# A change to a kernel

A Trainium2 kernel in raw Bass. Each change is traced through the code before it is run; then its result is given, and at the end why.

## The inputs

From the reference program:

~~~python
D_MODEL = 1024
BATCH = 1
SEQ = 2048
DEPTH = 1
CHUNK = 64
PLE_DIM = 256
CONV_DIM = 512
CONV_WIDTH = 31
N_HEADS = 8
N_KV_HEADS = 2
HEAD_DIM = 64
ATTN_DIM = N_HEADS * HEAD_DIM
KV_DIM = N_KV_HEADS * HEAD_DIM
GROUP = N_HEADS // N_KV_HEADS
WINDOW = 128
WINDOW_CHUNKS = WINDOW // CHUNK
ROPE_THETA = 10000.0
D_FF = 2816
FFN_CONV_WIDTH = 3
N_BRANCHES = 2
EPS = 1e-6
IN_DIM = 2 * CONV_DIM + ATTN_DIM + 2 * KV_DIM + N_BRANCHES * D_MODEL
kernel_name = "hybrid_conformer_swa_sink_gated_block"
_drawn_inputs = setup_inputs
def setup_inputs(seed: int = 0) -> dict:
    key = jax.random.key(seed)
    ks = jax.random.split(key, 24)
    L, D = DEPTH, D_MODEL
    gain = lambda k, n: 1.0 + _normal(k, (L, n), 0.05)
    return {
        "x": _normal(ks[0], (BATCH, SEQ, D), 1.0),
        "p": _normal(ks[1], (DEPTH, BATCH, SEQ, PLE_DIM), 1.0),
        "positions": (jnp.arange(SEQ, dtype=jnp.int32)[None, :]
                      + jax.random.randint(ks[2], (BATCH, 1), 0, 1024, dtype=jnp.int32)),
        "g_pre_mix": gain(ks[3], D),
        "w_in": _normal(ks[4], (L, D, IN_DIM), D ** -0.5),
        "conv_dw_w": _normal(ks[5], (L, CONV_WIDTH, CONV_DIM), CONV_WIDTH ** -0.5),
        "conv_dw_b": _normal(ks[6], (L, CONV_DIM), 0.02),
        "conv_ln_g": gain(ks[7], CONV_DIM),
        "conv_ln_b": _normal(ks[8], (L, CONV_DIM), 0.02),
        "w_conv_out": _normal(ks[9], (L, CONV_DIM, D), CONV_DIM ** -0.5),
        "attn_sinks": _normal(ks[10], (L, N_HEADS), 1.0),
        "w_attn_out": _normal(ks[11], (L, ATTN_DIM, D), ATTN_DIM ** -0.5),
        "w_out": _normal(ks[12], (L, D, D), D ** -0.5),
        "g_post_mix": gain(ks[13], D),
        "g_pre_ffn": gain(ks[14], D),
        "w_up": _normal(ks[15], (L, D, 2 * D_FF), D ** -0.5),
        "ffn_dw_w": _normal(ks[16], (L, FFN_CONV_WIDTH, D_FF), FFN_CONV_WIDTH ** -0.5),
        "ffn_dw_b": _normal(ks[17], (L, D_FF), 0.02),
        "w_down": _normal(ks[18], (L, D_FF, D), D_FF ** -0.5),
        "g_post_ffn": gain(ks[19], D),
        "w_ple": _normal(ks[20], (L, PLE_DIM, D), PLE_DIM ** -0.5),
        "w_ple_gate": _normal(ks[21], (L, D, D), D ** -0.5),
    }
def setup_inputs(seed=0):
    import zlib
    import numpy as np
    out = dict(_drawn_inputs(seed))
    spreads = {}
    factors = {'conv_ln_b': 3.695, 'attn_sinks': 8.0, 'ffn_dw_b': 5.066}
    for name, (base, spread) in spreads.items():
        noise = np.random.default_rng([zlib.crc32(name.encode()), seed]).standard_normal(out[name].shape)
        drawn = base * np.exp(spread * noise) if base else spread * noise
        out[name] = __import__('jax').numpy.asarray(drawn.astype(out[name].dtype))
    for name, factor in factors.items():
        out[name] = (out[name] * factor).astype(out[name].dtype)
    return out
~~~

## The kernel

This version passes the check below. Parts that the changes do not touch are left out, as marked.

~~~python
from contextlib import ExitStack
import numpy as np
import concourse.bass as bass
from concourse import mybir
F32 = mybir.dt.float32
F32R = mybir.dt.float32r
I32 = mybir.dt.int32
ALU = mybir.AluOpType
ACT = mybir.ActivationFunctionType
AX = mybir.AxisListType
ds = bass.ds
P = 128
D = 1024
SEQ = 2048
T = 512
CHUNKS = SEQ // T
TT = T // P
KD_ = D // P
CONV = 512
NC = CONV // P
# ... lines 21 to 23 left out
HD = 64
PAIRS = HEADS // 2
CH = 64
# ... lines 27 to 29 left out
FB = (0, 8, 16, NF)
FN = 8
PLE = 256
NP = PLE // P
EPS = 1e-6
SCALE = HD ** -0.5
SLOTS = 3
B_GLU = 0
B_QKV = B_GLU + 2 * NC
B_GA = B_QKV + PAIRS + 2
B_MRG = B_GA + KD_
B_WO = B_MRG + 2 * KD_
# ... lines 42 to 48 left out
B_WP = _at
B_PG = B_WP + NP * KD_ // 8
NB = B_PG + KD_
assert NB == 122
GB_BLOCK = [B_MRG + i for i in (0, 1, 3, 5, 8, 9, 12, 13)]
AT_BLOCK = [B_MRG + i for i in (2, 6, 10, 14)]
CV_BLOCK = [B_MRG + i for i in (4, 7, 11, 15)]
FIRST_MERGE = [b for i in range(4) for b in (GB_BLOCK[2 * i], GB_BLOCK[2 * i + 1], AT_BLOCK[i])] + CV_BLOCK
def block_order():
    order = [(0, b) for b in range(B_GLU, B_GA)]
    for c in range(CHUNKS):
# ... lines 60 to 65 stand in the diff
            ahead = 2 if q < 2 else 0
            order += [(c, b) for b in range(B_UP[q] + (2 if q else 0), B_DN[q])]
            order += [(c, B_DN[q] + FN + b) for b in range(ahead)]
            if c + 1 < CHUNKS and q == 2:
                order.append((c + 1, B_QKV))
# ... lines 71 to 77 stand in the diff
FRESH = []
LOADED = []
STORED = []
# ... lines 81 to 92 left out
COLS = {}
# ... lines 94 to 100 left out
X, LN, POST, PRE, PF = range(5)
def norm_order():
    order = [(X, 0), (LN, 0)]
    for c in range(CHUNKS):
        if c + 1 < CHUNKS:
            order.append((X, c + 1))
        order += [(POST, c), (PRE, c)]
        if c + 1 < CHUNKS:
            order.append((LN, c + 1))
# ... lines 110 to 115 stand in the diff
    SQ_AT[_key] = _count
    _count += NC if _key[0] == LN else KD_
TWO_PI = 2 * np.pi
# ... lines 119 to 123 left out
def build_kernel(nc, x, p, positions, weights, columns, identity, split_weights, out):
    with ExitStack() as ctx:
# ... lines 126 to 131 left out
        def sb(name, shape, dt, at=None):
            n = 4 * int(np.prod(shape[1:]))
            return nc.alloc_sbuf_tensor_at(name, shape, dt, offset=region(n) if at is None else at)
        K = 1024
        w_hi = sb("w_hi", [P, SLOTS, 8, P], F32R)
        at = region(SLOTS * 4 * K)
# ... lines 138 to 141 left out
        at = region(32 * K)
        ca_hi = sb("ca_hi", [P, KD_, T], F32R, at)
        ca_lo = sb("ca_lo", [P, KD_, T], F32R, at + 16 * K)
        f_hi = sb("f_hi", [P, FN, T], F32R, at)
        f_lo = sb("f_lo", [P, FN, T], F32R, at + 16 * K)
        ple_first = sb("ple_first", [P, 6, T], F32, at + 16 * K)
        ple_rest = sb("ple_rest", [P, 2, T], F32, at + 8 * K)
        at = region(32 * K)
        y_hi = sb("y_hi", [P, KD_, T], F32R, at)
        y_lo = sb("y_lo", [P, KD_, T], F32R, at + 16 * K)
        h = sb("h", [P, KD_, T], F32)
        at = region(16 * K)
        gate_a = sb("gate_a", [P, KD_, T], F32, at)
        acc = sb("acc", [P, KD_, T], F32, at)
        at = region(4 * (NC * (HALO + T) + NC * T))
# ... lines 157 to 167 left out
        at = region(2 * K)
        v_feat = sb("v_feat", [P, T], F32, at)
        r_last = sb("r_last", [P, T], F32, at)
        at = region(8 * K)
# ... lines 172 to 176 left out
        at = region(4 * K)
# ... lines 178 to 180 left out
        at = region(4 * K)
# ... lines 182 to 187 left out
        at = region(4 * K)
# ... lines 189 to 192 left out
        at = region(6 * K)
# ... lines 194 to 196 left out
        at = region(4 * K)
# ... lines 198 to 200 left out
        p_feat = sb("p_feat", [P, NP, T], F32, at)
        u_tmp = sb("u_tmp", [P, 2, T], F32, at)
        ssum = sb("ssum", [P, T], F32)
        sq = sb("sq", [P, 2, T], F32)
        r_row = sb("r_row", [P, T], F32)
        ident = sb("ident", [P, P], F32)
# ... lines 207 to 212 stand in the diff
        s_sink = sb("s_sink", [P, 2 * PAIRS], F32)
        s_sinke = sb("s_sinke", [P, 2, PAIRS], F32)
        s_den = sb("s_den", [P, 2, PAIRS], F32)
        s_rec = sb("s_rec", [P, 2, PAIRS], F32)
        ps = ctx.enter_context(nc.psum_tensor("ps", [P, 8, T], F32))
        BC = 7
# ... lines 219 to 223 left out
        GA_BANK = 2
# ... lines 225 to 227 left out
        WO_BANK = 0, 2, 6, 7, 1, 3, 4, 5
# ... lines 229 to 231 left out
        def column(name, i=0):
            first, n = COLS[name]
            return col[:, first + i:first + i + 1]
        def column_range(name):
            first, n = COLS[name]
# ... lines 237 to 250 left out
        def qk_bank(c, j):
            return (1, 3, 0, 2, 4)[j] if c else (0, 2, 1, 3, 4)[j]
# ... lines 253 to 259 stand in the diff
            return B_DN[q] + ((FB[q + 1] - FB[q]) * (j + 1) - 1) // 8
        def up_done(t, half):
            return up_block(1) + 1 if t < 2 else up_block(t) + half
        const_loaded, xh_loaded, pos_loaded, p_loaded, out_stored = map(
            sem, ("const_loaded", "xh_loaded", "pos_loaded", "p_loaded", "out_stored"))
        x_loaded = [sem(f"x_loaded_{t}") for t in range(TT)]
# ... lines 266 to 272 left out
        row_root, row_square, row_step, bc_ready = map(sem, ("row_root", "row_square", "row_step", "bc_ready"))
        sq_ready, ss_added, ss_zeroed, ssum_done = map(sem, ("sq_ready", "ss_added", "ss_zeroed", "ssum_done"))
# ... lines 275 to 278 left out
        qk_done, sm_step, sm_ready, exp_done, pn_step, pn_ready, t_done, pt_ready, \
            pv_done, ao_hi, ao_lo, gate_a_ready = map(sem, (
                "qk_done", "sm_step", "sm_ready", "exp_done", "pn_step", "pn_ready",
                "t_done", "pt_ready", "pv_done", "ao_hi", "ao_lo", "gate_a_ready"))
        ln_summed, mean_ready, ln_centred, ln_scaled, silu_ready, c_hi, c_lo = map(
            sem, ("ln_summed", "mean_ready", "ln_centred", "ln_scaled", "silu_ready", "c_hi", "c_lo"))
        gate_b_ready, part_a_ready, merged, yt_ready, y_hi_ready, y_lo_ready, y2_out = map(
            sem, ("gate_b_ready", "part_a_ready", "merged", "yt_ready", "y_hi_ready", "y_lo_ready", "y2_out"))
        mid_step, h_mid, u2_ready, u2_hi, u2_lo = map(sem, ("mid_step", "h_mid", "u2_ready", "u2_hi", "u2_lo"))
# ... lines 288 to 291 left out
        dn_first, dn_acc, dn_tile, p_hi, p_lo = map(
            sem, ("dn_first", "dn_acc", "dn_tile", "p_hi", "p_lo"))
        h3_step, h3_mid, h3_hi, h3_lo, ple_done, ple_out, ple_sig, ple_mul, out_ready = map(
            sem, ("h3_step", "h3_mid", "h3_hi", "h3_lo", "ple_done", "ple_out", "ple_sig", "ple_mul", "out_ready"))
# ... lines 296 to 298 left out
        def _(sp):
            sp.dma_start(col[:, :], columns).then_inc(const_loaded, 16)
            sp.dma_start(ident[:, :], identity).then_inc(const_loaded, 16)
            def load_x(c, k):
                sp.dma_start(x_in[:, 2 * k:2 * k + 2], x[c, :, 2 * k:2 * k + 2]).then_inc(x_loaded[k], 16)
            def load_h(c, k):
                sp.dma_start(h[:, 2 * k:2 * k + 2], x[c, :, 2 * k:2 * k + 2]).then_inc(xh_loaded, 16)
            def load_positions(c):
                sp.dma_start(pos_i[:, :], positions[0:1, ds(c * T, T)].broadcast_to([P, T])).then_inc(pos_loaded, 16)
            def load_block(n):
                b = ORDER[n][1]
                slot = n % SLOTS
                if n >= SLOTS:
                    sp.wait_ge(block_done, n - SLOTS + 1)
                    if FRESH[n - SLOTS]:
                        sp.wait_ge(w_stored[slot], STORED[n - SLOTS])
                if FRESH[n]:
                    sp.dma_start(w_stage[:, slot].rearrange("p k n -> p (k n)"), weights[b]).then_inc(w_loaded[slot], 16)
# ... lines 317 to 321 left out
            def store_block(n):
                b = ORDER[n][1]
                slot = n % SLOTS
                sp.wait_ge(w_lo_ready, FRESH[n])
# ... lines 326 to 332 left out
            for n in range(len(ORDER)):
# ... lines 334 to 336 left out
                rows_with = (CV_BLOCK[2], CV_BLOCK[3], B_WO, B_WO + 1) if c == 0 else range(B_MRG + 9, B_MRG + 9 + TT)
                if c + 1 < CHUNKS and b in rows_with:
                    sp.wait_ge(silu_ready, (c + 1) * NC)
                    load_x(c + 1, rows_with.index(b))
                if 0 <= n - PLACE[0, B_WO + KD_ - 1] < TT:
                    sp.wait_ge(y_lo_ready, KD_)
                    load_h(0, n - PLACE[0, B_WO + KD_ - 1])
# ... lines 344 to 349 stand in the diff
                    if c + 1 < CHUNKS:
                        load_positions(c + 1)
                load_block(n)
        @block.gpsimd
        def _(pool):
            for n in range(len(ORDER)):
                if FRESH[n]:
# ... lines 357 to 360 left out
                    for k in range(0, 8, 2):
                        last = nc.gpsimd.tensor_tensor(w_lo[:, slot, k:k + 2], w_stage[:, slot, k:k + 2],
# ... lines 363 to 365 left out
        def _(act):
            copy = nc.scalar.activation
            act.wait_ge(const_loaded, 32)
            act.wait_ge(setup, SETUPS)
            def done(c, b):
                act.wait_ge(block_done, PLACE[c, b] + 1)
            def square(kind, c, j, src, slot):
                q = SQ_AT[kind, c] + j
                act.wait_ge(ss_added, q + 1)
                copy(sq[:, slot], src, ACT.Square).then_inc(sq_ready, 1)
            def sum_root(kind, c, count):
                act.wait_ge(ssum_done, SUM_AT[kind, c] + 1)
                copy(r_row[:, :], ps[:, XS if kind == X else BC], ACT.Abs_reciprocal_sqrt, bias=column("eps"),
                     scale=1.0 / count).then_inc(row_root, 1)
                act.wait_ge(row_root, SUM_AT[kind, c] + 1)
                copy(sq[:, 0], r_row[:, :], ACT.Square).then_inc(row_square, 1)
# ... lines 382 to 386 left out
            def u_tile(c, f):
# ... lines 388 to 390 left out
                copy(u_hi[:, f], u_tmp[:, f % 2], ACT.Copy).then_inc(u_hi_ready, 1)
            def glu_gate(c, j):
# ... lines 393 to 395 left out
                copy(glu_sg[:, j % 2], ps[:, GLU_BANK[j][1]], ACT.Sigmoid).then_inc(glu_sig, 1)
            def sines(c):
                act.wait_ge(trig_ready, c * 2 + 1)
                copy(sin_t[:, :], trig[:, 0], ACT.Sin, scale=column("sin_sign")).then_inc(trig_done, 1)
                act.wait_ge(trig_ready, c * 2 + 2)
                copy(cos_t[:, :], trig[:, 1], ACT.Sin).then_inc(trig_done, 1)
# ... lines 402 to 409 left out
            def value_out(c):
                done(c, B_QKV + PAIRS + 1)
                copy(v_feat[:, :], ps[:, V_BANK], ACT.Copy).then_inc(v_out, 1)
            def value_rows(c):
# ... lines 414 to 416 left out
                copy(v_odd[:, :, :], v_new, ACT.Copy).then_inc(v_step, 1)
                act.wait_ge(v_step, c + 1)
                copy(v_even[0:CH, 0:TT], v_new[0:CH], ACT.Copy)
                copy(v_even[CH:P, 1:TT + 1], v_new[CH:P], ACT.Copy).then_inc(v_ready, 1)
            def attend_exp(c, i):
                for s in range(2):
                    act.wait_ge(sm_ready, c * SUB // 2 + i + 1)
                    for a in range(PAIRS):
                        copy(prob[:, s, a], ps[:, SC + a // 2, ds(2 * P * s + P * (a % 2), P)], ACT.Exp, bias=s_neg[:, 4 * (a // 2) + 2 * s + a % 2:][:, 0:1],
                             scale=SCALE, accum_out=s_den[:, s, a:a + 1])
                    copy(s_sinke[:, s].rearrange("p (g b) -> p g b", g=2),
                         s_sink[:, :].rearrange("p (g s b) -> p g s b", g=2, s=2)[:, :, s], ACT.Exp).then_inc(exp_done, 1)
# ... lines 429 to 444 stand in the diff
                    ao = four(ps[:, PV + s, 0:PAIRS * CH])
                    copy(ca_hi[:, NC:, now], ao, ACT.Copy).then_inc(ao_hi, 1)
# ... lines 447 to 451 left out
            def gate_b_tile(c, j):
# ... lines 453 to 455 left out
                copy(gate_b[:, j % 2], ps[:, GB_BANK[j % 2]], ACT.Sigmoid).then_inc(gate_b_ready, 1)
# ... lines 457 to 460 left out
            def silu(c, first, end):
                for j in range(first, end):
                    act.wait_ge(ln_scaled, c * NC + j + 1)
                    if j >= 2:
                        act.wait_ge(c_lo, c * NC + j - 1)
                    copy(silu_c[:, j % 2], conv_acc[:, j], ACT.Silu, bias=column("ln_b", j)).then_inc(silu_ready, 1)
                    act.wait_ge(silu_ready, c * NC + j + 1)
                    copy(ca_hi[:, j], silu_c[:, j % 2], ACT.Copy).then_inc(c_hi, 1)
            def merge_y(c, i):
# ... lines 470 to 478 stand in the diff
                square(PRE, c, j, h[:, j], j % 2)
            def u2_tile(c, j):
                act.wait_ge(u2_ready, c * KD_ + j + 1)
                copy(y_hi[:, j], u2_tmp[:, j % 2], ACT.Copy).then_inc(u2_hi, 1)
            def h_split(c, j):
                act.wait_ge(h_mid, c * KD_ + j + 1)
                copy(y_hi[:, j], h[:, j], ACT.Identity, bias=0.0, scale=column("g_pre_ffn", j)).then_inc(u2_hi, 1)
            def up(c, t):
# ... lines 487 to 491 left out
                copy(g_conv[:, t % 2], ps[:, up_bank(t)[0]], ACT.Identity, bias=column("ffn_b", t),
                     scale=column("ffn_w", 3 * t + 2)).then_inc(tap0_ready, 1)
                act.wait_ge(conv3_done, 2 * item)
                copy(g_act[:, t % 2], g_conv[:, t % 2], ACT.Gelu_apprx_tanh).then_inc(gelu_ready, 1)
            def up_round(c, t):
# ... lines 497 to 499 left out
                copy(f_hi[:, t % 8], f_tmp[:, t % 2], ACT.Copy).then_inc(f_hi_ready, 1)
            def first_down(c):
                for j in range(KD_):
                    done(c, dn_done(0, j))
                    copy(acc[:, j], ps[:, dn_bank(0, j)], ACT.Copy).then_inc(dn_first, 1)
            def h3_tile(c, j):
                act.wait_ge(h3_mid, c * KD_ + j + 1)
                copy(y_hi[:, j], h[:, j], ACT.Copy).then_inc(h3_hi, 1)
            def ple_evict(c, j):
                if j % 4 == 3:
                    done(c, B_WP + j // 4)
                else:
                    act.wait_ge(ple_done, c * 6 + j // 4 * 3 + j % 4 + 1)
                copy(ple_tile(c, j), ps[:, ple_bank(c, j)], ACT.Copy).then_inc(ple_out, 1)
            def ple_gate(c, j):
                done(c, B_PG + max(j, 3))
                if j >= 2:
                    act.wait_ge(ple_mul, c * KD_ + j - 1)
                copy(ple_sg[:, j % 2], ps[:, PG_BANK[j]], ACT.Sigmoid).then_inc(ple_sig, 1)
# ... lines 519 to 529 left out
            for c in range(CHUNKS):
# ... lines 531 to 542 left out
                for i in range(KD_ // 2):
                    if c:
                        gate_b_tile(c, 2 * i)
                        gate_b_tile(c, 2 * i + 1)
# ... lines 547 to 557 stand in the diff
                    for j in range(5):
                        mid_square(c, j)
                    glu_gate(c + 1, 1)
                    for j in range(5, KD_):
                        mid_square(c, j)
                    sum_root(PRE, c, D)
                    glu_gate(c + 1, 2)
                    for j in range(KD_):
# ... lines 566 to 573 stand in the diff
                    up(c, t)
                    up_round(c, t)
                up(c, FB[1])
# ... lines 577 to 585 left out
                    centred_squares(c + 1, 0, NC)
                up_round(c, FB[2])
                for t in range(FB[2] + 1, FB[3]):
# ... lines 589 to 605 stand in the diff
                    rope_swap(c + 1, 1)
                    h3_tile(c, 0)
                    for j in range(1, PAIRS - 1):
                        h3_tile(c, 2 * j - 1)
                        h3_tile(c, 2 * j)
# ... lines 611 to 614 left out
                    ple_evict(c, 1)
                    h3_tile(c, 6)
                    ple_evict(c, 2)
                    ple_evict(c, 3)
                    h3_tile(c, 7)
                    value_out(c + 1)
                    for j in range(4, KD_):
# ... lines 622 to 633 stand in the diff
                    silu(c + 1, 0, NC)
                for j in range(4, KD_):
                    ple_gate(c, j)
# ... lines 637 to 641 left out
            act.wait_ge(out_stored, CHUNKS * 16 * KD_)
        @block.tensor
        def _(pe):
# ... lines 645 to 657 left out
            def full_block(c, b, bank, hi, lo, between=None):
                ready(c, b)
                for k in range(8):
                    if k == 4 and between is not None:
                        between()
                    last = product(ps[:, bank], c, b, k, hi[:, k], lo[:, k], k == 0, k == 7)
                last.then_inc(block_done, 1)
            def by_tile(c, b, banks, hi, lo, hi_there, lo_there, count, between=None):
                n = len(banks)
                for k in range(8):
# ... lines 668 to 671 left out
                    slot, first = PLACE[c, b + k * n // 8] % SLOTS, k * n % 8
                    pe.wait_ge(hi_there, count + k + 1)
# ... lines 674 to 676 left out
                    pe.wait_ge(lo_there, count + k + 1)
                    for o in range(n):
                        last = nc.tensor.matmul(ps[:, banks[o]], w_hi[:, slot, first + o], lo[:, k], start=False,
                                                stop=(k == 7))
                    if (k + 1) * n % 8 == 0:
                        last.then_inc(block_done, 1)
            def token_sums(kind, c):
# ... lines 684 to 689 stand in the diff
                by_tile(c, B_GLU + 2 * j, GLU_BANK[j], u_hi, u_lo, u_hi_ready, u_lo_ready, c * KD_, between)
            def queries_keys(c):
                for j in range(PAIRS + 1):
                    if c == 0:
                        pe.wait_ge(glu_done, (2, 2, 3, 3, 4)[j])
                    full_block(c, B_QKV + j, qk_bank(c, j), u_hi, u_lo)
                full_block(c, B_QKV + PAIRS + 1, V_BANK, u_hi, u_lo)
# ... lines 697 to 716 left out
            def attend(c, i):
                for n in range(2):
                    if i:
                        pe.wait_ge(gate_a_ready, c * KD_ + 2 * i + n - 1)
# ... lines 721 to 743 left out
            def gate_b_block(c, j, between=None):
                if j >= 2:
                    pe.wait_ge(gate_b_ready, c * KD_ + j - 1)
                elif j == 1:
                    pe.wait_ge(gate_a_ready, c * KD_ + KD_ - 1)
# ... lines 749 to 762 left out
            def conv_outs(c, i):
                b = CV_BLOCK[i]
                ready(c, b)
                if i == 0:
                    pe.wait_ge(gate_a_ready, c * KD_ + KD_)
# ... lines 768 to 773 left out
                for k in range(NC):
                    pe.wait_ge(c_lo, c * NC + k + 1)
# ... lines 776 to 778 left out
            def conv_mean(c):
# ... lines 780 to 782 left out
                nc.tensor.matmul(ps[:, BC], ones[:, :], ssum[:, :], start=True, stop=True).then_inc(mean_ready, 1)
            def up(c, t, between=None):
# ... lines 785 to 790 stand in the diff
                    full_block(c, up_block(t) + half, up_bank(t)[half], y_hi, y_lo)
                    if half == 0 and between is not None:
                        between()
            def down(c, q, between=None):
                count = FB[q + 1] - FB[q]
# ... lines 796 to 828 left out
                for j in range(2 if paired else 0, KD_):
                    free(j)
                    if j == 4 and between is not None:
                        between()
                    for k in range(count):
                        if (count * j + k) % 8 == 0:
                            ready(c, B_DN[q] + (count * j + k) // 8)
                        at, last = part(j, k)
                        if at % 8 == 7:
# ... lines 838 to 844 stand in the diff
                    if j >= 2:
                        pe.wait_ge(ple_out, c * KD_ + j - 1)
# ... lines 847 to 852 stand in the diff
            token_sums(X, 0)
            for j in range(NC):
# ... lines 855 to 857 left out
            for c in range(CHUNKS):
                more = c + 1 < CHUNKS
# ... lines 860 to 886 left out
                by_tile(c, B_WO, WO_BANK[0:4], y_hi, y_lo, y_hi_ready, y_lo_ready, c * KD_)
                pe.wait_ge(merged, c * KD_ + KD_)
                if more:
                    token_sums(X, c + 1)
# ... lines 891 to 897 stand in the diff
                    pe.wait_ge(y2_out, c * KD_ + 6)
                    glu_pair(c + 1, 1)
                    glu_pair(c + 1, 2)
                    token_sums(PRE, c)
# ... lines 902 to 910 stand in the diff
                    token_sums(PRE, c)
                for t in range(2, FB[1] + 1):
# ... lines 913 to 917 left out
                for t in range(FB[2] + 1, FB[3]):
                    if more and t == FB[2] + 1:
                        up(c, t, between=lambda: token_sums(LN, c + 1))
                    else:
                        up(c, t)
                if more:
                    pe.wait_ge(ft_ready, (c + 1) * NF - 1)
# ... lines 925 to 931 stand in the diff
                    token_sums(PF, c)
                    full_block(c + 1, B_QKV + 2, qk_bank(c + 1, 2), u_hi, u_lo)
                    pe.wait_ge(dn_acc, (c + 1) * 2 * KD_)
                    for j in range(3, PAIRS + 1):
                        full_block(c + 1, B_QKV + j, qk_bank(c + 1, j), u_hi, u_lo)
                    full_block(c + 1, B_QKV + PAIRS + 1, V_BANK, u_hi, u_lo)
                    pe.wait_ge(rope_done, (c + 1) * (PAIRS + 1) + 1)
                    ple_tiles(c, 0, KD_)
# ... lines 940 to 954 stand in the diff
                    pe.wait_ge(v_ready, c + 2)
                ple_gate(c, 5)
                pe.wait_ge(ple_out, c * KD_ + KD_)
# ... lines 958 to 961 left out
        def _(dve):
            V = nc.vector
            dve.sem_inc(ss_added, 2)
            V.memset(ones[:, :], 1.0).then_inc(setup, 1)
# ... lines 966 to 973 left out
            def done(c, b):
                dve.wait_ge(block_done, PLACE[c, b] + 1)
# ... lines 976 to 982 stand in the diff
                V.tensor_tensor(ssum[:, :], ssum[:, :], sq[:, 0], ALU.mult).then_inc(row_step, 1)
                dve.wait_ge(row_step, 2 * at + 2)
                V.scalar_tensor_tensor(r_row[:, :] if kind == X else ps[:, BC], ssum[:, :], 1.5, r_row[:, :],
                                       ALU.add, ALU.mult).then_inc(bc_ready, 1)
                dve.wait_ge(bc_ready, at + 1)
            def zero_sum():
                V.memset(ssum[:, :], 0.0).then_inc(ss_zeroed, 1)
            def add_square(kind, c, j):
                q = SQ_AT[kind, c] + j
                dve.wait_ge(ss_zeroed, SUM_AT[kind, c] + 1)
                dve.wait_ge(sq_ready, q + 1)
                dve.wait_ge(ss_added, q + 2)
                V.tensor_tensor(ssum[:, :], ssum[:, :], sq[:, j % 2], ALU.add).then_inc(ss_added, 1)
# ... lines 996 to 1003 left out
            def u_rest(c, f):
                dve.wait_ge(u_hi_ready, c * KD_ + f + 1)
                V.tensor_tensor(u_lo[:, f], u_tmp[:, f % 2], u_hi[:, f].bitcast(F32), ALU.subtract).then_inc(u_lo_ready, 1)
# ... lines 1007 to 1035 left out
            def tap(j):
# ... lines 1037 to 1040 left out
                first, last, bank = next((f, l, b) for f, (l, b) in zip((0,) + tuple(r[0] + 1 for r in runs), runs) if t <= l)
# ... lines 1042 to 1048 left out
                else:
                    dve.wait_ge(conv_tap, max(last_tap[j], last_tap[j - 2]) if j >= 2 and t == first else last_tap[j])
# ... lines 1051 to 1067 left out
            def glu(c, j):
                dve.wait_ge(glu_sig, c * NC + j + 1)
                V.tensor_tensor(conv_in[:, j, HALO:], ps[:, GLU_BANK[j][0]], glu_sg[:, j % 2], ALU.mult).then_inc(glu_done, 1)
# ... lines 1071 to 1102 left out
            def score_maxima(c, i):
                scores = ps[:, SC:SC + 2].rearrange("p g (n k) -> p (g n) k", k=P)
                dve.wait_ge(qk_done, c * SUB // 2 + i + 1)
                if c == 0 and i == 0:
                    for g in range(2):
                        first = scores[:, 4 * g:4 * g + 2, CH:]
                        last = V.tensor_tensor(first, first, prev_bias[:, :].unsqueeze(1).broadcast_to([P, 2, CH]), ALU.add)
# ... lines 1110 to 1162 left out
            def merge(c, i):
                done(c, CV_BLOCK[i])
                done(c, AT_BLOCK[i])
                for n in range(2):
# ... lines 1167 to 1176 left out
                    V.tensor_tensor(y_lo[:, 2 * i + n], y_tmp[:, n], y_hi[:, 2 * i + n].bitcast(F32),
                                    ALU.subtract).then_inc(y_lo_ready, 1)
# ... lines 1179 to 1183 left out
            def merge_conv(i):
                done(0, CV_BLOCK[i])
                for n in range(2):
# ... lines 1187 to 1195 left out
                    V.tensor_tensor(y_lo[:, 2 * i + n], y_tmp[:, n], y_hi[:, 2 * i + n].bitcast(F32),
                                    ALU.subtract).then_inc(y_lo_ready, 1)
            def normed(c, j, gain, step):
                V.scalar_tensor_tensor(h_tmp[:, j % 2], acc[:, j], column(gain, j), ps[:, BC],
                                       ALU.mult, ALU.mult).then_inc(step, 1)
            def residual(c, j, step, there):
                dve.wait_ge(step, c * KD_ + j + 1)
                V.tensor_tensor(h[:, j], h[:, j], h_tmp[:, j % 2], ALU.add).then_inc(there, 1)
# ... lines 1204 to 1208 left out
            def u2_rest(c, j):
                dve.wait_ge(u2_hi, c * KD_ + j + 1)
                V.tensor_tensor(y_lo[:, j], u2_tmp[:, j % 2], y_hi[:, j].bitcast(F32), ALU.subtract).then_inc(u2_lo, 1)
            def edges(c):
                at = c * 2
                if c:
                    dve.wait_ge(halo_kept, c * NF)
                V.tensor_tensor(ffn_edge[:, :, :], ffn_halo[:, :, :],
                                ffn_weight(0).unsqueeze(2).broadcast_to([P, NF, 2]), ALU.mult).then_inc(edge_step, 1)
                V.tensor_tensor(ffn_et[:, :], ffn_halo[:, :, 1], ffn_weight(1), ALU.mult).then_inc(edge_step, 1)
                dve.wait_ge(edge_step, at + 2)
                V.tensor_tensor(ffn_edge[:, :, 0], ffn_edge[:, :, 0], ffn_et[:, :], ALU.add).then_inc(edge_ready, 1)
                dve.wait_ge(edge_ready, c + 1)
            def keep_root():
                dve.wait_ge(bc_ready, SUM_AT[PRE, CHUNKS - 1] + 1)
                V.tensor_copy(r_last[:, :], ps[:, BC]).then_inc(r_ready, 1)
                dve.wait_ge(r_ready, 1)
            def h_rest(c, j):
                dve.wait_ge(u2_hi, c * KD_ + j + 1)
                V.scalar_tensor_tensor(y_lo[:, j], h[:, j], column("g_pre_ffn", j), y_hi[:, j].bitcast(F32),
                                       ALU.mult, ALU.subtract).then_inc(u2_lo, 1)
# ... lines 1230 to 1253 left out
            def up_rest(c, t, among=0):
                dve.wait_ge(f_hi_ready, c * NF + t + 1)
# ... lines 1256 to 1261 stand in the diff
                else:
                    dve.wait_ge(dn_acc, c * 2 * KD_ + j + 1)
                if q == 2 and j % 4 != 3 and not (j == 0 and c + 1 == CHUNKS):
                    tiles = [t for t in range(KD_) if t % 4 != 3]
                    dve.wait_ge(dn_tile, c * len(tiles) + tiles.index(j) + (1 if c + 1 < CHUNKS else 0))
# ... lines 1267 to 1269 left out
            def h3_tile(c, j):
                if j >= 2:
                    dve.wait_ge(h3_mid, c * KD_ + j - 1)
                normed(c, j, "g_post_ffn", h3_step)
                residual(c, j, h3_step, h3_mid)
            def h3_rest(c, j):
                dve.wait_ge(h3_hi, c * KD_ + j + 1)
                V.tensor_tensor(y_lo[:, j], h[:, j], y_hi[:, j].bitcast(F32), ALU.subtract).then_inc(h3_lo, 1)
            def ple_add(c, j):
                item = c * KD_ + j + 1
                dve.wait_ge(ple_sig, item)
                dve.wait_ge(ple_out, item)
                if j >= 2:
                    dve.wait_ge(out_ready, item - 2)
                V.tensor_tensor(ple_t[:, j % 2], ple_tile(c, j), ple_sg[:, j % 2], ALU.mult).then_inc(ple_mul, 1)
                dve.wait_ge(ple_mul, item)
# ... lines 1286 to 1306 left out
            for c in range(CHUNKS):
# ... lines 1308 to 1311 left out
                if c == 0:
                    dve.wait_ge(gate_a_ready, KD_)
# ... lines 1314 to 1328 left out
                else:
                    for i in range(KD_ // 2):
# ... lines 1331 to 1366 stand in the diff
                    dve.wait_ge(bc_ready, SUM_AT[PRE, c] + 1)
                    dve.wait_ge(h_mid, (c + 1) * KD_)
# ... lines 1369 to 1394 left out
                for j in range(KD_):
# ... lines 1396 to 1398 left out
                    if more and j >= 4:
                        add_square(LN, c + 1, j - 4)
                up_rest(c, FB[2])
                for t in range(FB[2] + 1, FB[3]):
# ... lines 1403 to 1412 stand in the diff
                    if more and t == FB[2] + 3:
                        ln_scale(c + 1)
                for j in range(KD_):
# ... lines 1416 to 1442 stand in the diff
                    ln_rest(c + 1, 0, NC)
                for j in range(4, KD_):
                    ple_add(c, j)
            dve.wait_ge(row_root, len(SUM_AT))
def _tiles(w, rows, cols):
    return [w[r * P:(r + 1) * P, n * P:(n + 1) * P] for r, n in zip(rows, cols)]
def across_groups(w, axis):
    order = [h * HD + d for a in range(PAIRS) for h in (a, a + PAIRS) for d in range(HD)]
    return np.take(w, order, axis=axis)
def weight_stream(w_in, w_conv_out, w_attn_out, w_out, w_up, w_down, w_ple, w_ple_gate):
# ... lines 1453 to 1466 left out
    first = 2 * NC
# ... lines 1468 to 1545 left out
~~~

## The check

Each version is built for the chip and then run in the instruction-level simulator with its race detector on. The run must end, and the outputs must be finite and agree with the reference within bounds. A version can fail by a data race, a semaphore race, a deadlock, NaN or inf, wrong values, a read of memory that it has not written, or a refusal by the build. The simulator fills memory that was never written with NaN and refuses most reads of bytes that still belong to an earlier tile.

## Change 1, to the kernel above

~~~diff
--- before.py
+++ after.py
@@ -60,6 +60,8 @@
         order += [(c, b) for b in range(B_GA, B_MRG)]
         order += [(c, b) for b in (FIRST_MERGE if c == 0 else range(B_MRG, B_WO))]
         order += [(c, b) for b in range(B_WO, B_UP[0])]
+        if c + 1 == CHUNKS:
+            order.append((c, B_WP))
         if c + 1 < CHUNKS:
             order += [(c + 1, b) for b in range(B_GLU, B_QKV)]
         for q in range(3):
@@ -71,7 +73,7 @@
             order += [(c, b) for b in range(B_DN[q], B_UP[q + 1] if q < 2 else B_WP)]
         if c + 1 < CHUNKS:
             order += [(c + 1, b) for b in range(B_QKV + 1, B_GA)]
-        order += [(c, b) for b in range(B_WP, NB)]
+        order += [(c, b) for b in range(B_WP + (c + 1 == CHUNKS), NB)]
     return order
 ORDER = block_order()
 PLACE = {cb: n for n, cb in enumerate(ORDER)}
@@ -110,6 +112,7 @@
         order.append((PF, c))
     return order
 SUM_AT = {key: n for n, key in enumerate(norm_order())}
+LAST_DIRECT = (POST, CHUNKS - 1), (PF, CHUNKS - 1)
 SQ_AT = {}
 _count = 0
 for _key in SUM_AT:
@@ -207,6 +210,7 @@
         ones = sb("ones", [P, P], F32)
         col = sb("col", [P, NCOL], F32)
         prev_bias = sb("prev_bias", [P, CH], F32)
+        warmed = sb("warmed", [P, 1], F32)
         s_max = sb("s_max", [P, 2 * PAIRS], F32)
         s_m = sb("s_m", [P, 2 * PAIRS], F32)
         s_neg = sb("s_neg", [P, 2 * PAIRS], F32)
@@ -253,7 +257,7 @@
         def cv_bank(c, i):
             return AT_BANK if c == 0 and i % 2 else CV_BANK
         def ple_bank(c, j):
-            return ((1, 6) if c + 1 < CHUNKS else (0, 2))[j % 2]
+            return ((1, 6) if c + 1 < CHUNKS else (6, 4))[j % 2]
         def ple_tile(c, j):
             return ple_last[:, j] if c + 1 == CHUNKS else ple_first[:, j] if j < 6 else ple_rest[:, j - 6]
         def dn_done(q, j):
@@ -344,6 +348,9 @@
                 if c and 0 <= b - (B_MRG + 2) < TT:
                     sp.wait_ge(out_stored, c * 16 * KD_)
                     load_h(c, b - (B_MRG + 2))
+                if c + 1 == CHUNKS and b == B_WO:
+                    sp.wait_ge(c_lo, CHUNKS * NC)
+                    sp.dma_start(p_feat[:, :, :], p[c]).then_inc(p_loaded, 16)
                 if b == B_UP[0] + SLOTS + 3:
                     sp.wait_ge(u2_lo, c * KD_ + KD_)
                     sp.dma_start(p_feat[:, :, :], p[c]).then_inc(p_loaded, 16)
@@ -429,16 +436,18 @@
             def store(c, f):
                 act.wait_ge(out_ready, c * KD_ + f + 1)
                 act.dma_start(out[c, :, f], h[:, f]).then_inc(out_stored, 16)
+            def gate_a_tile(c, j):
+                done(c, B_GA + j)
+                copy(gate_a[:, j], ps[:, GA_BANK + j % 2], ACT.Sigmoid).then_inc(gate_a_ready, 1)
             def attend(c, i):
                 more = i + 1 < SUB // 2
+                if i == 0 and c > 0:
+                    act.wait_ge(ple_mul, c * KD_)
+                gate_a_tile(c, 2 * i)
                 for s in range(2):
                     act.wait_ge(t_done, c * SUB + 2 * i + s + 1)
                     copy(probT[:, s], four(ps[:, PV + s]), ACT.Copy).then_inc(pt_ready, 1)
-                if i == 0 and c > 0:
-                    act.wait_ge(ple_mul, c * KD_)
-                for s in range(2):
-                    done(c, B_GA + 2 * i + s)
-                    copy(gate_a[:, 2 * i + s], ps[:, GA_BANK + s], ACT.Sigmoid).then_inc(gate_a_ready, 1)
+                gate_a_tile(c, 2 * i + 1)
                 for s in range(2):
                     act.wait_ge(pv_done, c * SUB + 2 * i + s + 1)
                     now = ds(2 * CH * i + CH * s, CH)
@@ -470,9 +479,16 @@
                 for j in (2 * i, 2 * i + 1):
                     act.wait_ge(yt_ready, c * KD_ + j + 1)
                     copy(y_hi[:, j], y_tmp[:, j % 2], ACT.Copy).then_inc(y_hi_ready, 1)
-            def out_projection(c, j):
+            def warm_root():
+                copy(warmed[:, :], column("eps"), ACT.Abs_reciprocal_sqrt)
+            def p_round(c, count):
+                act.wait_ge(p_loaded, 16 * (count // NP + 1))
+                for k in range(NP):
+                    copy(f_hi[:, FN - NP + k], p_feat[:, k], ACT.Copy).then_inc(p_hi, 1)
+            def out_square(c, j):
                 done(c, B_WO + max(j, 3))
                 square(POST, c, j, ps[:, WO_BANK[j]], j % 2)
+            def out_copy(c, j):
                 copy(acc[:, j], ps[:, WO_BANK[j]], ACT.Copy).then_inc(y2_out, 1)
             def mid_square(c, j):
                 act.wait_ge(h_mid, c * KD_ + j + 1)
@@ -547,11 +563,18 @@
                     merge_y(c, i)
                 if more:
                     x_norm(c + 1)
+                else:
+                    done(c, AT_BLOCK[-1])
+                    p_round(c, c * NP)
                 for j in range(KD_):
                     if more and j < 4:
                         u_tile(c + 1, 2 * j)
                         u_tile(c + 1, 2 * j + 1)
-                    out_projection(c, j)
+                    if not more and j == KD_ - 1:
+                        warm_root()
+                    out_square(c, j)
+                    if more or j < KD_ - 1:
+                        out_copy(c, j)
                 sum_root(POST, c, D)
                 if more:
                     glu_gate(c + 1, 0)
@@ -566,8 +589,14 @@
                         u2_tile(c, j)
                     glu_gate(c + 1, 3)
                 else:
+                    ple_evict(c, 0)
+                    out_copy(c, KD_ - 1)
+                    ple_evict(c, 1)
+                    ple_evict(c, 2)
                     for j in range(KD_):
                         h_split(c, j)
+                        if j == 0:
+                            ple_evict(c, 3)
                         mid_square(c, j)
                     sum_root(PRE, c, D)
                 for t in range(FB[0], FB[1]):
@@ -589,17 +618,14 @@
                     up(c, t)
                     up_round(c, t)
                     if t == FB[2] + 1:
-                        act.wait_ge(p_loaded, (c + 1) * 16)
-                        for k in range(NP):
-                            copy(f_hi[:, FN - NP + k], p_feat[:, k], ACT.Copy).then_inc(p_hi, 1)
+                        p_round(c, c * NP if more else (c + 1) * NP)
                         if more:
                             sum_root(LN, c + 1, CONV)
                 for j in range(KD_):
+                    if not more and j == KD_ - 1:
+                        warm_root()
                     act.wait_ge(dn_acc, c * 2 * KD_ + KD_ + j + 1)
                     square(PF, c, j, acc[:, j], j % 2)
-                if not more:
-                    ple_evict(c, 0)
-                    ple_evict(c, 1)
                 sum_root(PF, c, D)
                 if more:
                     rope_swap(c + 1, 0)
@@ -622,12 +648,12 @@
                         ple_evict(c, j)
                     value_rows(c + 1)
                 else:
-                    for j in range(2, 6):
+                    for j in range(4, 7):
                         ple_evict(c, j)
                     for j in range(KD_):
                         h3_tile(c, j)
-                        if j in (1, 2):
-                            ple_evict(c, j + 5)
+                        if j == 0:
+                            ple_evict(c, 7)
                 for j in range(4):
                     ple_gate(c, j)
                 if more:
@@ -684,6 +710,13 @@
                 pe.wait_ge(ss_added, SQ_AT[kind, c] + (NC if kind == LN else KD_) + 2)
                 nc.tensor.matmul(ps[:, XS if kind == X else BC], ones[:, :], ssum[:, :], start=True,
                                  stop=True).then_inc(ssum_done, 1)
+            def sums_but_last(kind, c):
+                pe.wait_ge(y2_out, c * KD_ + 4)
+                pe.wait_ge(ss_added, SQ_AT[kind, c] + KD_ - 1 + 2)
+                nc.tensor.matmul(ps[:, BC], ones[:, :], ssum[:, :], start=True, stop=False)
+            def sums_of_last(kind, c):
+                pe.wait_ge(sq_ready, SQ_AT[kind, c] + KD_)
+                nc.tensor.matmul(ps[:, BC], ones[:, :], sq[:, (KD_ - 1) % 2], start=False, stop=True).then_inc(ssum_done, 1)
             def glu_pair(c, j, between=None):
                 if j == 2:
                     pe.wait_ge(glu_done, c * NC + 1)
@@ -785,6 +818,9 @@
                 if t == 2:
                     if c + 1 < CHUNKS:
                         pe.wait_ge(glu_done, (c + 1) * NC + NC)
+                    else:
+                        pe.wait_ge(y2_out, c * KD_ + KD_)
+                        pe.wait_ge(ple_out, c * KD_ + 4)
                 else:
                     pe.wait_ge(ft_ready, c * NF + (t - 2 if t < 5 else t - 1))
                 for half in range(2):
@@ -838,7 +874,7 @@
                             last.then_inc(block_done, 1)
                         elif k == count - 1:
                             last.then_inc(dn_tile, 1)
-            def ple_tiles(c, first, end):
+            def ple_tiles(c, first, end, between=None):
                 for j in range(first, end):
                     if j % 4 == 0:
                         ready(c, B_WP + j // 4)
@@ -847,6 +883,8 @@
                     for k in range(NP):
                         last = product(ps[:, ple_bank(c, j)], c, B_WP + j // 4, (NP * j + k) % 8, f_hi[:, FN - NP + k],
                                        f_lo[:, FN - NP + k], k == 0, k == NP - 1)
+                        if j == first and k == 0 and between is not None:
+                            between()
                     last.then_inc(block_done if j % 4 == 3 else ple_done, 1)
             def ple_gate(c, j):
                 full_block(c, B_PG + j, PG_BANK[j], y_hi, y_lo)
@@ -891,7 +929,8 @@
                 for j in range(4, KD_):
                     if more and WO_BANK[j] == XS:
                         pe.wait_ge(row_step, 2 * SUM_AT[X, c + 1] + 1)
-                    full_block(c, B_WO + j, WO_BANK[j], y_hi, y_lo)
+                    full_block(c, B_WO + j, WO_BANK[j], y_hi, y_lo,
+                               between=(lambda: sums_but_last(POST, c)) if not more and j == KD_ - 1 else None)
                 if more:
                     pe.wait_ge(y2_out, c * KD_ + 6)
                     glu_pair(c + 1, 0, between=lambda: token_sums(POST, c))
@@ -902,9 +941,11 @@
                     pe.wait_ge(y2_out, c * KD_ + KD_)
                     glu_pair(c + 1, 3)
                 else:
-                    token_sums(POST, c)
-                pe.wait_ge(y2_out, c * KD_ + KD_)
-                if more:
+                    pe.wait_ge(p_lo, c * NP + NP)
+                    pe.wait_ge(y2_out, c * KD_ + 7)
+                    ple_tiles(c, 0, 4, between=lambda: sums_of_last(POST, c))
+                if more:
+                    pe.wait_ge(y2_out, c * KD_ + KD_)
                     pe.wait_ge(glu_done, (c + 1) * NC + 3)
                 by_tile(c, B_UP[0], UP_BANK[0] + UP_BANK[1], y_hi, y_lo, u2_hi, u2_lo, c * KD_)
                 if not more:
@@ -925,7 +966,7 @@
                     full_block(c + 1, B_QKV, qk_bank(c + 1, 0), u_hi, u_lo)
                 down(c, 2)
                 pe.wait_ge(ft_ready, (c + 1) * NF)
-                pe.wait_ge(p_lo, c * NP + NP)
+                pe.wait_ge(p_lo, (c + 1) * NP + (0 if more else NP))
                 if more:
                     full_block(c + 1, B_QKV + 1, qk_bank(c + 1, 1), u_hi, u_lo)
                     pe.wait_ge(ln_scaled, (c + 2) * NC)
@@ -940,15 +981,16 @@
                     pe.wait_ge(rope_done, (c + 1) * (PAIRS + 1) + 4)
                     pe.wait_ge(ple_out, c * KD_ + 7)
                 else:
-                    ple_tiles(c, 0, 2)
-                    token_sums(PF, c)
-                    ple_tiles(c, 2, 6)
-                    ple_tiles(c, 6, KD_)
-                    pe.wait_ge(ple_out, c * KD_ + KD_)
+                    def last_sums():
+                        sums_but_last(PF, c)
+                        sums_of_last(PF, c)
+                    ple_tiles(c, 4, KD_, between=last_sums)
                 by_tile(c, B_PG, PG_BANK[0:4], y_hi, y_lo, h3_hi, h3_lo, c * KD_,
                         between=(lambda: value_rows(c + 1)) if more else None)
                 if more:
                     pe.wait_ge(rope_done, (c + 2) * (PAIRS + 1))
+                else:
+                    pe.wait_ge(ple_out, c * KD_ + KD_)
                 pe.wait_ge(dn_acc, (c + 1) * 2 * KD_)
                 ple_gate(c, 4)
                 if more:
@@ -976,7 +1018,8 @@
             def token_norm(kind, c, count):
                 at = SUM_AT[kind, c]
                 dve.wait_ge(ssum_done, at + 1)
-                dve.wait_ge(row_root, at + 1)
+                if (kind, c) in LAST_DIRECT:
+                    dve.sem_inc(ss_added, 1)
                 V.tensor_scalar(ssum[:, :], ps[:, XS if kind == X else BC], -0.5 / count, -0.5 * EPS, ALU.mult, ALU.add).then_inc(row_step, 1)
                 dve.wait_ge(row_step, 2 * at + 1)
                 dve.wait_ge(row_square, at + 1)
@@ -1256,6 +1299,11 @@
                 V.tensor_tensor(f_lo[:, t % 8], f_tmp[:, t % 2], f_hi[:, t % 8].bitcast(F32),
                                 ALU.subtract).then_inc(f_lo_ready, 1)
                 taps(among)
+            def p_rest(count):
+                for k in range(NP):
+                    dve.wait_ge(p_hi, count + k + 1)
+                    V.tensor_tensor(f_lo[:, FN - NP + k], p_feat[:, k],
+                                    f_hi[:, FN - NP + k].bitcast(F32), ALU.subtract).then_inc(p_lo, 1)
             def add_down(c, q, j):
                 if q == 1:
                     dve.wait_ge(dn_first, c * KD_ + j + 1)
@@ -1331,36 +1379,56 @@
                         merge(c, i)
                 if more:
                     x_norm(c + 1)
+                else:
+                    p_rest(c * NP)
                 zero_sum()
                 for j in range(4):
                     if more:
                         u_pair(c + 1, 2 * j)
                     add_square(POST, c, j)
-                for j in range(4, KD_):
+                for j in range(4, KD_ if more else KD_ - 1):
                     add_square(POST, c, j)
+                if not more:
+                    edges(c)
+                    dve.wait_ge(xh_loaded, (c + 1) * 16 * TT)
                 token_norm(POST, c, D)
-                zero_sum()
-                if more:
+                if more:
+                    zero_sum()
                     glu_halo(c + 1)
-                edges(c)
-                dve.wait_ge(bc_ready, SUM_AT[POST, c] + 1)
-                dve.wait_ge(xh_loaded, (c + 1) * 16 * TT)
-                for j in range(KD_ + 1):
-                    if j < KD_:
+                    edges(c)
+                    dve.wait_ge(bc_ready, SUM_AT[POST, c] + 1)
+                    dve.wait_ge(xh_loaded, (c + 1) * 16 * TT)
+                    for j in range(KD_ + 1):
+                        if j < KD_:
+                            if j >= 2:
+                                dve.wait_ge(h_mid, c * KD_ + j - 1)
+                            normed(c, j, "g_post_mix", mid_step)
+                        if j >= 1:
+                            residual(c, j - 1, mid_step, h_mid)
+                        if j >= 2:
+                            add_square(PRE, c, j - 2)
+                        if j == 1:
+                            glu(c + 1, 0)
+                        if j == 6:
+                            glu(c + 1, 1)
+                    add_square(PRE, c, KD_ - 1)
+                else:
+                    for j in range(KD_):
+                        if j == KD_ - 1:
+                            dve.wait_ge(y2_out, CHUNKS * KD_)
                         if j >= 2:
                             dve.wait_ge(h_mid, c * KD_ + j - 1)
                         normed(c, j, "g_post_mix", mid_step)
-                    if j >= 1:
-                        residual(c, j - 1, mid_step, h_mid)
-                    if not more and j >= 1:
-                        h_rest(c, j - 1)
-                    if j >= 2:
-                        add_square(PRE, c, j - 2)
-                    if more and j == 1:
-                        glu(c + 1, 0)
-                    if more and j == 6:
-                        glu(c + 1, 1)
-                add_square(PRE, c, KD_ - 1)
+                        residual(c, j, mid_step, h_mid)
+                        if j == 0:
+                            zero_sum()
+                        if j >= 1:
+                            h_rest(c, j - 1)
+                        if j >= 2:
+                            add_square(PRE, c, j - 2)
+                    h_rest(c, KD_ - 1)
+                    add_square(PRE, c, KD_ - 2)
+                    add_square(PRE, c, KD_ - 1)
                 token_norm(PRE, c, D)
                 if more:
                     glu(c + 1, 2)
@@ -1403,10 +1471,7 @@
                     up(c, t)
                     up_rest(c, t)
                     if t == FB[2] + 1:
-                        for k in range(NP):
-                            dve.wait_ge(p_hi, c * NP + k + 1)
-                            V.tensor_tensor(f_lo[:, FN - NP + k], p_feat[:, k],
-                                            f_hi[:, FN - NP + k].bitcast(F32), ALU.subtract).then_inc(p_lo, 1)
+                        p_rest(c * NP if more else (c + 1) * NP)
                     if more and t == FB[2] + 1:
                         token_norm(LN, c + 1, CONV)
                         zero_sum()
@@ -1416,27 +1481,31 @@
                     add_down(c, 2, j)
                     if j:
                         add_square(PF, c, j - 1)
-                add_square(PF, c, KD_ - 1)
+                if more:
+                    add_square(PF, c, KD_ - 1)
                 token_norm(PF, c, D)
+                dve.wait_ge(p_lo, (c + 1) * NP + (0 if more else NP))
                 if more:
                     key_halo(c + 1)
-                dve.wait_ge(bc_ready, SUM_AT[PF, c] + 1)
-                dve.wait_ge(p_lo, c * NP + NP)
-                h3_tile(c, 0)
-                if more:
+                    dve.wait_ge(bc_ready, SUM_AT[PF, c] + 1)
+                    h3_tile(c, 0)
                     rope(c + 1, 0)
-                h3_rest(c, 0)
-                for j in range(1, PAIRS):
-                    h3_tile(c, 2 * j - 1)
-                    h3_tile(c, 2 * j)
-                    h3_rest(c, 2 * j - 1)
-                    if more:
+                    h3_rest(c, 0)
+                    for j in range(1, PAIRS):
+                        h3_tile(c, 2 * j - 1)
+                        h3_tile(c, 2 * j)
+                        h3_rest(c, 2 * j - 1)
                         rope(c + 1, j)
-                    h3_rest(c, 2 * j)
-                h3_tile(c, 7)
-                if more:
+                        h3_rest(c, 2 * j)
+                    h3_tile(c, 7)
                     rope(c + 1, PAIRS)
-                h3_rest(c, 7)
+                    h3_rest(c, 7)
+                else:
+                    for j in range(KD_):
+                        h3_tile(c, j)
+                        if j:
+                            h3_rest(c, j - 1)
+                    h3_rest(c, KD_ - 1)
                 for j in range(4):
                     ple_add(c, j)
                 if more:
~~~

### Trace

1. The diff in order.
 - Block order: the last chunk takes `B_WP` before its first up block, and later `range(B_WP + 1, NB)`.
 - `LAST_DIRECT` names two norm keys. `warmed` is a new [P, 1] SBUF tensor.
 - `ple_bank` for the last chunk becomes (6, 4).
 - SP adds a second `p_feat` load at `B_WO` of the last chunk.
 - ACT: the gate_a copies are interleaved with the `probT` copies. `warm_root`, `p_round`, `out_square` and `out_copy` are new, and the last chunk's `ple_evict` calls move.
 - PE: `sums_but_last` and `sums_of_last` write bank BC = 7. There are new waits at up t = 2, a `between` in `ple_tiles`, and moved ple tiles.
 - DVE: `token_norm` drops `dve.wait_ge(row_root, at + 1)` and gains `sem_inc(ss_added, 1)` for the two last keys. `p_rest` is new, and the last chunk's mid and h3 loops are rewritten.

2. Does the early `B_WP` keep stream and consumer in step? PE for c = 3 runs WO 0..7, then `ple_tiles(c, 0, 4)`, which uses block `B_WP` and ends with `block_done` at j = 3, then `B_UP[0]`. The order list gives the same sequence. Later `ple_tiles(c, 4, 8)` uses `B_WP + 1`, the first block of the shortened tail. `PLACE` keeps one entry per key. In step.

3. Do the p counts agree for c = 3, NP = 2? The loads bring `p_loaded` to 64 and then 80. `p_round(3, 6)` waits 16 * 4 = 64, and `p_round(3, 8)` waits 80. `p_hi` goes 6 to 8, then 10. `p_rest` waits 7, 8 and then 9, 10. PE waits `p_lo` 8, then 10. The counts fit. The neighbours that share the `p_feat` region stand in left-out lines, so the early load's aliasing cannot be settled beyond its `c_lo` wait of 16.

4. Can the early p tiles trample attention output? `f_hi[:, 6:8]` lies over `ca_hi[:, 6:8]`, and `f_lo` likewise over `ca_lo`. ACT first does `done(c, AT_BLOCK[-1])`, after which no attention block reads those tiles. DVE writes `f_lo` only after `p_hi`. The up rounds for t = 6, 7 rewrite the slots after up blocks that PE issues behind the ple tiles. This place is ordered.

5. Do `sums_but_last` and the `ss_added` bump fit? Let S = SQ_AT[POST, 3]. DVE starts `ss_added` at 2, and seven adds give S + 9, which is the PE wait S + 7 + 2. Square 6 needs only WO block 6, so the wait in the middle of block 7 can be met. Bank 7 held WO tile 3, and `y2_out` at 28 says that tile was copied. Square 7 goes to `sq[:, 1]` after S + 8, when square 5 has been added. `sums_of_last` waits `sq_ready` S + 8. The `sem_inc` comes after `wait_ge(ssum_done)` and gives S + 10. PRE square 1 waits for exactly S + 10, so `sq[:, 1]` is free by then. The arithmetic closes.

6. Are banks 6 and 4 free for ple tiles 0..3? Bank 6 held WO tile 2 and bank 4 held WO tile 6. PE waits `y2_out` c * 8 + 7, so seven copies are finished. Tiles 2 and 3 wait on `ple_out`. WO tile 7 is in bank 5. Its copy is postponed, DVE waits `y2_out` 32 before tile 7 of `normed`, and up t = 2 waits 32 as well. No overlap appears in the printed lines.

7. What did the removed `row_root` wait order? ACT's `sum_root` reads `ps[:, XS if kind == X else BC]` and only then increments `row_root`. DVE's first instruction in `token_norm` reads the same bank and increments `row_step`. Before, DVE waited for ACT's read. Now DVE waits only for `ssum_done`, the same signal that ACT waits for, so both may read one bank together. `row_square` is waited for only ahead of the third step. That protects `r_row` and the write to BC, not the first read. The Trainium skill's PSUM page counts ScalarE-read against VectorE-read on one bank and quadrant as a collision, different addresses or not.

8. Does anything else lean on `row_step` meaning that ACT has finished? PE has this in the output projection for `more` chunks: `if more and WO_BANK[j] == XS: pe.wait_ge(row_step, 2 * SUM_AT[X, c + 1] + 1)`, and then a full block into that bank. XS's number is left out, but the loop covers banks 1, 3, 4, 5 and the guard is written for one of them.
 Take c = 0. `norm_order` starts (X,0), (LN,0), (X,1), so SUM_AT[X, 1] = 2 and the wait is `row_step` 5. DVE gives that increment with its `tensor_scalar`, two increments per norm. Before the change it stood after `row_root` 3, so 5 implied that ACT's root had read XS. Now the chain is PE `ssum_done` 3, DVE `tensor_scalar`, `row_step` 5, PE matmul with start into XS. ACT's read hangs on `ssum_done` 3 alone and lies on no path into that matmul.

9. Could another wait restore this order? `full_block` brings `ready(c, b)`, which concerns weights. Up to this block of chunk 0, SP's loads wait on `block_done`, `w_stored`, `y_lo_ready` and `silu_ready`, all signalled independently of this root. The `merged` and `y_lo_ready` waits stand before the X sums. The first printed PE wait on ACT after the loop is `y2_out` c * 8 + 6, which is too late for the block inside it. DVE's later wait on `row_square` follows `row_step` 5 and cannot order it backwards. The WAR on XS is open, in addition to the read pair. The same shape recurs at c = 1 and 2.

10. Remaining places. The moved gate_a copies keep their `block_done` waits, and the `ple_mul` wait now precedes both. `warm_root` writes `warmed` from `column("eps")`, which is loaded at the start, and nothing reads it. In the last PF sum, add 6 gives SQ_AT[PF, 3] + 9 and square 7 feeds PE directly. The final h3 loop keeps `bc_ready`, since `token_norm` ends with that wait. No loop of waits shows.

11. Weighing: the counts and banks of the rearranged last chunk hold in the printed lines. The removed wait applies to every norm. It leaves ACT and DVE reading one PSUM bank unordered from the first norm on. For the next chunk's X norm it also leaves PE's write of XS unordered with ACT's read. A detector that follows semaphore order should report a race before any value differs. The forecast is a data race. The remaining doubt is whether read against read is reported and which bank XS is.

Verdict before the run: it fails with a data race (chance of passing: 14 in 100).

### Result

The version failed with a data race.

~~~text
PsumBankConflict: PSUM bank conflict (core 0): Activation READ(ps) and the earlier DVE READ(ps) both use PSUM bank 5, partitions 0-31, and nothing orders them: the earlier instruction is DVE instruction #17 and engine Activation is only synchronized with DVE instructions through #16.
Prior Instruction I-18979 : DVE TensorScalarPtr wait:S[ssum_done]>=1 out=[dt.float32@ssum_104_set:[[512, 128], [1, 512]]] in=[dt.float32@ps_set+2560:[[4096, 128], [1, 512]], -0.00048828125, -0.0000005] op0=AluOpType.mult reverse0=False op1=AluOpType.add reverse1=False apply_transpose=False is_tensor_scalar_addr=False is_scalar_tensor_tensor=False is_tensor_tensor_scan=False negate_second_output=False  update:S[row_step]++1
Current Instruction I-2910 : ACT Activation wait:S[ssum_done]>=1 out=[dt.float32@r_row_106_set:[[512, 128], [1, 512]]] in=[dt.float32@ps_set+2560:[[4096, 128], [1, 512]], dt.float32@col_109_set+266:[[267, 128], [1, 1]], 0.0009765625, 0] func=ActivationFunctionType.Abs_reciprocal_sqrt  update:S[row_root]++1
~~~

## Trying a fix

Steps 7 and 8 found this. `ps_set+2560` is bank 5, so `XS` is 5, also `WO_BANK[7]`. DVE's TensorScalarPtr and ACT's root both wait only for `ssum_done` 1; `dve.wait_ge(row_root, at + 1)` must return before the first read, which also restores the meaning of `row_step` for PE.

~~~diff
--- before.py
+++ after.py
@@ -1021,4 +1021,5 @@
                 if (kind, c) in LAST_DIRECT:
                     dve.sem_inc(ss_added, 1)
+                dve.wait_ge(row_root, at + 1)
                 V.tensor_scalar(ssum[:, :], ps[:, XS if kind == X else BC], -0.5 / count, -0.5 * EPS, ALU.mult, ALU.add).then_inc(row_step, 1)
                 dve.wait_ge(row_step, 2 * at + 1)
~~~

DVE now reads `XS` or `BC` only after ACT's root has read it, for every norm, and `row_step` 5 again implies that read. No cycle appears: the root needs `ssum_done` alone, and the `ss_added` bump stays ahead of the new wait. The remaining risk lies in the last chunk, which the first fault hid: the early `p_feat` load and ple banks 6 and 4 against regions and `dn_bank` in left-out lines. Chance of passing: 80 in 100.

The patched version passed the check.

The run confirms that one restored wait clears the report and that the last chunk's early load, ple banks and sums pass too; the patched version was not run on a chip. It cures the fault and gives up only the overlap of the two engines' reads, which the change had opened. The forecast's risk about regions and `dn_bank` rested on left-out lines and did not appear.

## Why change 1 failed

The deciding rule is that ScalarE and VectorE may not read one PSUM bank and quadrant unordered. The Trainium skill's PSUM page states it. Before the change, the wait for `row_root` in `token_norm` kept that order for every norm, whichever of `XS` and `BC` held the sum.

A chip would be harmed too, by the same page: read against read from these two engines raised `PSUM_COLLISION`, status 1004, with mostly wrong data, when the accesses overlapped in time. This version was not run on a chip.

The trace in hindsight. Step 7 decided it. One detail of step 7 is false: `row_square` is waited for ahead of the second computation of `token_norm`, the `tensor_tensor` that multiplies by `sq[:, 0]`, not ahead of the third. The conclusion stands, since that wait still comes after the first read.

The result settles both doubts of step 11: the checker does report two reads, and `XS` is one of the banks of step 8's loop.

The second fault of steps 8 and 9, PE's WO tile 7 overwriting `XS` while ACT may still read it, follows from the same deletion but was not reported, since the run stopped at the first norm. The patched version does not have it, because `row_step` 5 there again implies `row_root` 3. Step 3 is false in placing all the neighbours of `p_feat` in left-out lines: `u_tmp`, placed at the same `at`, is printed. Step 3 left the aliasing of `p_feat` open; the patched version keeps that load and passes the check.

To carry over. When a wait is removed because later waits seem to cover the data, check the first PSUM access behind it: accesses by two different engines among TensorE, ScalarE and VectorE need an order if they share a bank and quadrant, and that includes a ScalarE read and a VectorE read released by the same semaphore. Check also which other engines used the following increment as proof that the first reader had finished.
